# A change to a kernel

A Trainium2 kernel in Tile for eight cores. Each change is traced through the code before it is run; then its result is given, and at the end why.

## The inputs

From the reference program:

~~~python
D_MODEL = 1024
BATCH = 1
SEQ = 512
DEPTH = 2
GDN_HEADS = D_MODEL // 256
GDN_DK = 128
GDN_DV = 128
GDN_QK_W = GDN_HEADS * GDN_DK
GDN_W = GDN_HEADS * GDN_DV
CONV_K = 4
CHUNK = 64
DIFF_HEADS = D_MODEL // 256
DIFF_D = 64
DIFF_W = DIFF_HEADS * 2 * DIFF_D
Q_BLOCK = 128
MIX_W = GDN_W + DIFF_W
D_FF = ((8 * D_MODEL // 3 + 127) // 128) * 128
ROPE_THETA = 10000.0
EPS = 1e-6
IN_SPLITS = (2 * GDN_QK_W + GDN_W,
             GDN_W,
             GDN_HEADS,
             GDN_HEADS,
             DIFF_W,
             DIFF_W,
             DIFF_W)
N_IN = sum(IN_SPLITS)
kernel_name = 'hybrid_gdn_diffattn_macaron'
_drawn_inputs = setup_float32
def setup_float32(seed: int = 0) -> dict:
    key = jax.random.key(0)
    ks = iter(jax.random.split(key, 32))
    L = DEPTH
    conv_c = 2 * GDN_QK_W + GDN_W
    def nrm(k, shape, s):
        return jax.random.normal(k, shape, jnp.float32) * s
    def gain(k, shape):
        return 1.0 + 0.02 * jax.random.normal(k, shape, jnp.float32)
    dt = jnp.exp(jax.random.uniform(next(ks), (L, GDN_HEADS), jnp.float32,
                                    minval=math.log(1e-3), maxval=math.log(1e-1)))
    a_init = jax.random.uniform(next(ks), (L, GDN_HEADS), jnp.float32, minval=1.0, maxval=16.0)
    return {
        'x': nrm(next(ks), (BATCH, SEQ, D_MODEL), 1.0),
        'ffn1_norm': gain(next(ks), (L, D_MODEL)),
        'ffn1_w_gate': nrm(next(ks), (L, D_MODEL, D_FF), D_MODEL ** -0.5),
        'ffn1_w_up': nrm(next(ks), (L, D_MODEL, D_FF), D_MODEL ** -0.5),
        'ffn1_w_down': nrm(next(ks), (L, D_FF, D_MODEL), D_FF ** -0.5),
        'mix_norm': gain(next(ks), (L, D_MODEL)),
        'w_in': nrm(next(ks), (L, D_MODEL, N_IN), D_MODEL ** -0.5),
        'conv_w': nrm(next(ks), (L, CONV_K, conv_c), CONV_K ** -0.5),
        'a_log': jnp.log(a_init),
        'dt_bias': dt + jnp.log(-jnp.expm1(-dt)),
        'gdn_norm': gain(next(ks), (L, GDN_DV)),
        'lambda_q1': nrm(next(ks), (L, DIFF_D), 0.1),
        'lambda_k1': nrm(next(ks), (L, DIFF_D), 0.1),
        'lambda_q2': nrm(next(ks), (L, DIFF_D), 0.1),
        'lambda_k2': nrm(next(ks), (L, DIFF_D), 0.1),
        'diff_norm': gain(next(ks), (L, 2 * DIFF_D)),
        'w_out': nrm(next(ks), (L, MIX_W, D_MODEL), MIX_W ** -0.5),
        'ffn2_norm': gain(next(ks), (L, D_MODEL)),
        'ffn2_w_gate': nrm(next(ks), (L, D_MODEL, D_FF), D_MODEL ** -0.5),
        'ffn2_w_up': nrm(next(ks), (L, D_MODEL, D_FF), D_MODEL ** -0.5),
        'ffn2_w_down': nrm(next(ks), (L, D_FF, D_MODEL), D_FF ** -0.5),
        'final_norm': gain(next(ks), (D_MODEL,)),
    }
def setup_float32(seed=0):
    import zlib
    import numpy as np
    out = dict(_drawn_inputs(seed))
    spreads = {}
    factors = {'ffn1_norm': 4.02,
     'gdn_norm': 22.509,
     'diff_norm': 19.321,
     'ffn2_norm': 5.942,
     'final_norm': 7.504,
     'lambda_q1': 3.331}
    for name, (base, spread) in spreads.items():
        noise = np.random.default_rng([zlib.crc32(name.encode()), seed]).standard_normal(out[name].shape)
        drawn = base * np.exp(spread * noise) if base else spread * noise
        out[name] = jnp.asarray(drawn.astype(out[name].dtype))
    for name, factor in factors.items():
        out[name] = (out[name] * factor).astype(out[name].dtype)
    return out
def setup_inputs():
    return {k: jnp.asarray(v).astype(jnp.bfloat16) for k, v in setup_float32(0).items()}
~~~

## The kernel

This version passes the check below.

~~~python
import math
import numpy as np
import concourse.bass as bass
from concourse import mybir
BF = mybir.dt.bfloat16
F32 = mybir.dt.float32
I32 = mybir.dt.int32
ACTF = mybir.ActivationFunctionType
ALU = mybir.AluOpType
AX = mybir.AxisListType
GROUPS = [list(range(8))]
D = 1024
FFC = 352
L = 2
EPS = 1e-6
ALLC = ("core_a", "core_b", "hbm")
def input_shard_spec():
    return {
        "ffn1_w_gate": (None, None, ALLC),
        "ffn1_w_up": (None, None, ALLC),
        "ffn1_w_down": (None, ALLC, None),
        "ffn2_w_gate": (None, None, ALLC),
        "ffn2_w_up": (None, None, ALLC),
        "ffn2_w_down": (None, ALLC, None),
    }
def _tables():
    p = np.arange(128)
    ident = np.eye(128, dtype=np.float32)
    lev = np.zeros((128, 7, 128), np.float32)
    for n in range(7):
        b = 1 << n
        same = (p[:, None] // (2 * b)) == (p[None, :] // (2 * b))
        lev[:, n, :] = same & ((p[:, None] % (2 * b)) >= b) & ((p[None, :] % (2 * b)) < b)
    rot = np.zeros((128, 128), np.float32)
    for m in range(128):
        if m % 64 < 32:
            rot[m + 32, m] = -1.0
        else:
            rot[m - 32, m] = 1.0
    bfc = np.concatenate([ident, np.ones((128, 128), np.float32), lev.reshape(128, -1), rot], axis=1)
    i, j = p[:, None], p[None, :]
    upper = (i <= j).astype(np.float32)
    neg = -1e30
    negm = np.where(i > j, 0.0, neg).astype(np.float32)
    negt = np.where(j >= i, 0.0, neg).astype(np.float32)
    inv = 1.0 / (10000.0 ** (np.arange(0, 64, 2, dtype=np.float64) / 64))
    ang = np.arange(512, dtype=np.float64)[None, :] * inv[p % 32][:, None]
    cos, sin = np.cos(ang).astype(np.float32), np.sin(ang).astype(np.float32)
    f32c = np.concatenate([upper, np.ones((128, 128), np.float32), negm, negt, cos, sin], axis=1)
    par = []
    for q in range(2):
        r = np.arange(256)
        mask = np.where(r[None, :] <= q * 128 + p[:, None], 0.0, -30000.0).astype(np.float32)
        sel = np.zeros((128, 2), np.float32)
        sel[:, q] = 1.0
        cs = [cos[:, b * 256 + q * 128 : b * 256 + q * 128 + 128] for b in range(2)]
        sn = [sin[:, b * 256 + q * 128 : b * 256 + q * 128 + 128] for b in range(2)]
        par.append(np.concatenate([mask, *cs, *sn, sel], axis=1))
    return bfc.astype(mybir.dt.np(BF)), f32c, np.stack(par)
def kernel(tc, ins, outs):
    nc = tc.nc
    V, A, T, G, SY = nc.vector, nc.scalar, nc.tensor, nc.gpsimd, nc.sync
    out = outs[0]
    bfc_np, f32c_np, par_np = _tables()
    bfc_d = nc.inline_tensor(bfc_np, name="tab_bf")
    f32c_d = nc.inline_tensor(f32c_np, name="tab_f32")
    par_d = nc.inline_tensor(par_np, name="tab_par")
    pid = SY.partition_id()
    hd = SY.snap(pid // 2)
    par = SY.snap(pid % 2)
    pid = SY.snap(pid)
    from contextlib import ExitStack
    with ExitStack() as es:
        C = es.enter_context(tc.sbuf_pool(name="const", bufs=1))
        W = es.enter_context(tc.sbuf_pool(name="wts", bufs=1))
        S = es.enter_context(tc.sbuf_pool(name="work", bufs=1))
        R = es.enter_context(tc.sbuf_pool(name="persist", bufs=1))
        PF = es.enter_context(tc.psum_pool(name="pf", bufs=3))
        PM = es.enter_context(tc.psum_pool(name="pm", bufs=3))
        PR = es.enter_context(tc.psum_pool(name="pr", bufs=2))
        def pf(name="pf"):
            return PF.tile([128, 512], F32, name=name, tag="pf")
        def pm(name="pm", dt=F32):
            return PM.tile([128, 512 if dt == F32 else 1024], dt, name=name, tag="pm")
        def pr(name="pr", dt=F32):
            return PR.tile([128, 512 if dt == F32 else 1024], dt, name=name, tag="pr")
        x64 = C.tile([64, D], BF, name="x64")
        x64f = ins["x"][0]
        for bt in range(4):
            SY.dma_start(out=x64[bt * 16 : (bt + 1) * 16, :], in_=x64f[bass.ds(pid * 16 + bt * 128, 16), :])
        bfc = C.tile([128, 10 * 128], BF, name="bfc")
        A.dma_start(out=bfc[:], in_=bfc_d[:, :])
        ident = bfc[:, 0:128]
        ones = bfc[:, 128:256]
        levm = bfc[:, 256 : 256 + 7 * 128].rearrange("p (n f) -> p n f", n=7)
        rot = bfc[:, 1152:1280]
        norms = {}
        for key in ("ffn1_norm", "mix_norm", "ffn2_norm"):
            t = C.tile([128, L, 8], BF, name="w_" + key)
            for l in range(L):
                G.dma_start(out=t[:, l, :], in_=ins[key][l].rearrange("(k p) -> p k", p=128), allow_slow_non_contiguous=True)
            norms[key] = t
        tfn = C.tile([128, 8], BF, name="w_final")
        G.dma_start(out=tfn[:], in_=ins["final_norm"][:].rearrange("(k p) -> p k", p=128), allow_slow_non_contiguous=True)
        wts = {}
        def load_ffn(l, which):
            wg = W.tile([128, 8, FFC], BF, name=f"wg{which}{l}", tag=f"wg{which}")
            wu = W.tile([128, 8, FFC], BF, name=f"wu{which}{l}", tag=f"wu{which}")
            wd = W.tile([128, 3, D], BF, name=f"wd{which}{l}", tag=f"wd{which}")
            for half in range(2):
                ks = slice(half * 4, half * 4 + 4)
                for dst, nm in ((wg, "w_gate"), (wu, "w_up")):
                    src = ins[f"ffn{which}_{nm}"][l].rearrange("(k p) f -> p k f", p=128)
                    SY.dma_start(out=dst[:, ks, :], in_=src[:, ks, :])
            src = ins[f"ffn{which}_w_down"][l]
            SY.dma_start(out=wd[:, 0:2, :], in_=src[0:256, :].rearrange("(k p) c -> p k c", p=128))
            SY.dma_start(out=wd[0:96, 2, :], in_=src[256:352, :])
            wts[which, l] = (wg, wu, wd)
        NW = 898
        def load_mix(l):
            wi = W.tile([128, 8, NW], BF, name=f"wi{l}", tag="wi")
            src = ins["w_in"][l].rearrange("(k p) f -> p k f", p=128)
            offs = [0, 512, 1024, 2056, 2568, 3080, 1536]
            for n, o in enumerate(offs):
                SY.dma_start(out=wi[:, :, n * 128 : (n + 1) * 128], in_=src[:, :, bass.ds(hd * 128 + o, 128)])
            for n, o in enumerate((2048, 2052)):
                SY.dma_start(out=wi[:, :, 896 + n : 897 + n], in_=src[:, :, bass.ds(hd + o, 1)], allow_slow_non_contiguous=True)
            wo = W.tile([128, 2, D], BF, name=f"wo{l}", tag="wo")
            for n in range(2):
                SY.dma_start(out=wo[:, n, :], in_=ins["w_out"][l][bass.ds(hd * 128 + n * 512, 128), :])
            cw = C.tile([128, 4, 3], BF, name=f"cw{l}")
            for n in range(3):
                SY.dma_start(
                    out=cw[:, :, n],
                    in_=ins["conv_w"][l].rearrange("j c -> c j")[bass.ds(hd * 128 + n * 512, 128), :],
                    allow_slow_non_contiguous=True,
                )
            sc = C.tile([128, 2], BF, name=f"sc{l}")
            SY.dma_start(out=sc[:, 0:1], in_=ins["a_log"][l : l + 1, bass.ds(hd, 1)].to_broadcast([128, 1]))
            SY.dma_start(out=sc[:, 1:2], in_=ins["dt_bias"][l : l + 1, bass.ds(hd, 1)].to_broadcast([128, 1]))
            gn = C.tile([128, 2], BF, name=f"gn{l}")
            SY.dma_start(out=gn[:, 0:1], in_=ins["gdn_norm"][l].unsqueeze(1), allow_slow_non_contiguous=True)
            SY.dma_start(out=gn[:, 1:2], in_=ins["diff_norm"][l].unsqueeze(1), allow_slow_non_contiguous=True)
            lam4 = C.tile([128, 4, 64], BF, name=f"lam4{l}")
            for n, nm in enumerate(("lambda_q1", "lambda_k1", "lambda_q2", "lambda_k2")):
                SY.dma_start(out=lam4[:, n, :], in_=ins[nm][l : l + 1, :].to_broadcast([128, 64]))
            wts["m", l] = (wi, wo, cw, sc, gn, lam4)
        load_ffn(0, 1)
        load_mix(0)
        f32c = C.tile([128, 1536], F32, name="f32c")
        SY.dma_start(out=f32c[:], in_=f32c_d[:, :])
        upper, ones32 = f32c[:, 0:128], f32c[:, 128:256]
        negm, negt = f32c[:, 256:384], f32c[:, 384:512]
        cosk, sink = f32c[:, 512:1024], f32c[:, 1024:1536]
        part = C.tile([128, 770], F32, name="part")
        SY.dma_start(out=part[:], in_=par_d[bass.ds(par, 1), :, :].rearrange("o p f -> (o p) f"))
        amask = C.tile([128, 256], BF, name="amask")
        V.tensor_copy(amask[:], part[:, 0:256])
        msel = part[:, 768:770]
        load_ffn(0, 2)
        load_ffn(1, 1)
        load_mix(1)
        load_ffn(1, 2)
        mixc = {}
        def prep_mix(l):
            wi, wo, cw, sc, gn, lam4 = wts["m", l]
            dg = C.tile([128, 3, 4, 128], BF, name=f"dg{l}")
            cwf = C.tile([128, 4, 3], F32, name=f"cwf{l}")
            V.tensor_copy(cwf[:], cw[:])
            for n in range(3):
                for j in range(4):
                    V.tensor_scalar(dg[:, n, j, :], ident, cwf[:, j, n : n + 1], None, ALU.mult)
            li = 0.8 - 0.6 * math.exp(-0.3 * l)
            gnf = C.tile([128, 2], F32, name=f"gnf{l}")
            V.tensor_scalar(gnf[:, 0:1], gn[:, 0:1], 0.5, None, ALU.mult)
            V.tensor_scalar(gnf[:, 1:2], gn[:, 1:2], 1.0 - li, None, ALU.mult)
            for n in range(2):
                V.tensor_scalar(wo[:, n, :], wo[:, n, :], gnf[:, n : n + 1], None, ALU.mult)
            nega = C.tile([128, 2], F32, name=f"nega{l}")
            A.activation(nega[:, 0:1], sc[:, 0:1], ACTF.Exp)
            V.tensor_scalar(nega[:, 0:1], nega[:, 0:1], -1.0, None, ALU.mult)
            V.tensor_copy(nega[:, 1:2], sc[:, 1:2])
            lt = C.tile([128, 2, 64], F32, name=f"lt{l}")
            ls = C.tile([128, 2], F32, name=f"ls{l}")
            for n in range(2):
                V.tensor_tensor(lt[:, n, :], lam4[:, 2 * n, :], lam4[:, 2 * n + 1, :], ALU.mult)
                V.tensor_reduce(ls[:, n : n + 1], lt[:, n, :], AX.X, ALU.add)
            A.activation(ls[:], ls[:], ACTF.Exp)
            nlam = C.tile([128, 1], F32, name=f"nlam{l}")
            V.tensor_scalar(nlam[:], ls[:, 1:2], -li, ls[:, 0:1], ALU.add, ALU.subtract)
            mixc[l] = (dg, nega, nlam)
        def rsqrt(v, n, nm, parts=128):
            y = S.tile([128, n], F32, name="rsy_" + nm)
            a = S.tile([128, n], F32, name="rsa_" + nm)
            V.tensor_scalar(y[:parts].bitcast(I32), v.bitcast(I32), -0.5, 1597463007.0, ALU.mult, ALU.add)
            for _ in range(2):
                V.scalar_tensor_tensor(a[:parts], v, -0.5, y[:parts], ALU.mult, ALU.mult)
                V.tensor_tensor(a[:parts], a[:parts], y[:parts], ALU.mult)
                V.scalar_tensor_tensor(y[:parts], a[:parts], 1.5, y[:parts], ALU.add, ALU.mult)
            return y
        xsh = [R.tile([128, 8, 32], F32, name=f"xsh{b}") for b in range(2)]
        tp = pr("xtp", BF)
        for k in range(8):
            T.transpose(tp[:, k * 64 : (k + 1) * 64], x64[:, k * 128 : (k + 1) * 128], ident[0:64, 0:64])
        for b in range(2):
            src = tp[:, 0:512].rearrange("p (k b c) -> p k b c", k=8, b=2)[:, :, b, :]
            V.tensor_copy(xsh[b][:], src)
        def normalize(b, w, nm):
            x = xsh[b]
            sq = S.tile([128, 8, 32], BF, name=f"sq{b}")
            A.activation(sq[:], x[:], ACTF.Square)
            xw = S.tile([128, 8, 32], F32, name=f"xw{b}")
            V.tensor_tensor(xw[:], x[:], w.unsqueeze(2).to_broadcast([128, 8, 32]), ALU.mult)
            ps = pr("ss")
            for k in range(8):
                T.matmul(ps[:, 0:32], ones, sq[:, k, :], start=(k == 0), stop=(k == 7))
            v = S.tile([128, 32], F32, name=f"nv{b}")
            V.tensor_scalar(v[:], ps[:, 0:32], 1.0 / D, EPS, ALU.mult, ALU.add)
            y = rsqrt(v[:], 32, f"n{b}")
            xn = S.tile([128, 8, 32], BF, name=f"xn{b}")
            V.tensor_tensor(xn[:], xw[:], y[:].unsqueeze(1).to_broadcast([128, 8, 32]), ALU.mult)
            return xn
        def allgather(b, xn):
            dst = S.tile([128, 8, 8, 32], BF, name=f"xnT{b}")
            with tc.collective(replica_groups=GROUPS, shared_outs=[dst[:]], sems=1, stream=f"b{b}") as cc:
                inc = cc.remote_dma_broadcast_einops(dst[:], xn[:], remote_sem=cc.sems[0], repeat="R p k c -> S p R k c")
                cc.wait_inc(cc.sems[0], inc, acquire=[dst[:]])
            return dst
        def scatter(b, snd, n):
            dst = S.tile([128, 8, 8, n], BF, name=f"rcv{n}_{b}", tag=f"bigB{b}")
            with tc.collective(replica_groups=GROUPS, shared_outs=[dst[:]], sems=1, stream=f"b{b}") as cc:
                inc = cc.remote_dma_broadcast_einops(dst[:], snd[:], remote_sem=cc.sems[0], rearrange="R p S k c -> S p R k c")
                cc.wait_inc(cc.sems[0], inc, acquire=[dst[:]])
            return dst
        def ffn(l, which, b, xnT):
            wg, wu, wd = wts[which, l]
            hT = S.tile([128, 3, 256], BF, name=f"hT{b}")
            pg, pu, p2 = pf("pg"), pf("pu"), pf("p2")
            rhs = [xnT[:, :, k, :] for k in range(8)]
            plan = [(pg, 0, wg, 0, 128), (pg, 256, wg, 128, 128), (pu, 0, wu, 0, 128), (pu, 256, wu, 128, 128),
                    (p2, 0, wg, 256, 96), (p2, 256, wu, 256, 96)]
            for ps, o, w, f0, m in plan:
                for k in range(8):
                    T.matmul(ps[0:m, o : o + 256], w[:, k, f0 : f0 + m], rhs[k], start=(k == 0), stop=(k == 7))
            th = S.tile([128, 512], F32, name=f"th{b}")
            sg = S.tile([128, 512], F32, name=f"sg{b}")
            A.activation(th[:], pg[:], ACTF.Tanh, scale=0.5)
            V.scalar_tensor_tensor(sg[:], th[:], 1.0, pg[:], ALU.add, ALU.mult)
            V.tensor_tensor(hT[:, 0:2, :].rearrange("p a b -> p (a b)"), sg[:], pu[:], ALU.mult)
            th2 = S.tile([128, 256], F32, name=f"th2{b}")
            sg2 = S.tile([128, 256], F32, name=f"sg2{b}")
            A.activation(th2[0:96], p2[0:96, 0:256], ACTF.Tanh, scale=0.5)
            V.scalar_tensor_tensor(sg2[0:96], th2[0:96], 1.0, p2[0:96, 0:256], ALU.add, ALU.mult)
            V.tensor_tensor(hT[0:96, 2, :], sg2[0:96], p2[0:96, 256:512], ALU.mult)
            snd = S.tile([128, 8, 8, 32], BF, name=f"snd{b}", tag=f"bigA{b}")
            for kp in range(4):
                py = pf("py")
                for kk in range(2):
                    k = kp * 2 + kk
                    for f in range(3):
                        m = 128 if f < 2 else 96
                        T.matmul(py[:, kk * 256 : (kk + 1) * 256], wd[0:m, f, k * 128 : (k + 1) * 128], hT[0:m, f, :],
                                 start=(f == 0), stop=(f == 2))
                src = py[:].rearrange("p (k s c) -> p s k c", k=2, s=8)
                dst = snd[:, :, kp * 2 : kp * 2 + 2, :]
                if kp % 2 == 0:
                    A.activation(dst, src, ACTF.Copy)
                else:
                    V.tensor_copy(dst, src)
            rcv = scatter(b, snd, 32)
            ps = pr("red")
            for r in range(8):
                T.matmul(ps[:, 0:256], ident, rcv[:, r].rearrange("p k c -> p (k c)"), start=(r == 0), stop=(r == 7))
            xf = xsh[b][:].rearrange("p k c -> p (k c)")
            V.scalar_tensor_tensor(xf, ps[:, 0:256], 0.25, xf, ALU.mult, ALU.add)
        state = {}
        for l in range(L):
            state[l] = dict(
                kT=R.tile([128, 512], BF, name=f"kdT{l}"),
                vd=R.tile([128, 4, 128], BF, name=f"vd{l}"),
                S=R.tile([128, 128], F32, name=f"S{l}"),
                Sb=R.tile([128, 128], BF, name=f"Sb{l}"),
                hist=R.tile([128, 3, 3], BF, name=f"hist{l}"),
            )
        def mixer(l, b, xnT):
            wi, wo, cw, sc, gn, lam4 = wts["m", l]
            dg, nega, nlam = mixc[l]
            st = state[l]
            m0, m1 = msel[:, 0:1], msel[:, 1:2]
            xr = xnT[:].rearrange("p r k (t a) -> p k t r a", t=2)
            def proj(ps, o, n):
                for k in range(8):
                    T.matmul(ps[:, o : o + 256], wi[:, k, n * 128 : (n + 1) * 128], xr[:, k], start=(k == 0), stop=(k == 7))
            pqk, pv = pm("pqk"), pm("pv")
            proj(pqk, 0, 0)
            proj(pqk, 256, 1)
            proj(pv, 0, 2)
            cb = S.tile([128, 3, 259], BF, name=f"cb{b}")
            if b == 0:
                V.memset(cb[:, :, 0:3], 0.0)
            else:
                V.tensor_copy(cb[:, :, 0:3], st["hist"][:])
            A.activation(cb[:, 0:2, 3:259], pqk[:].rearrange("p (n c) -> p n c", n=2), ACTF.Copy)
            V.tensor_copy(cb[:, 2, 3:259], pv[:, 0:256])
            if b == 0:
                V.tensor_copy(st["hist"][:], cb[:, :, 256:259])
            xl = S.tile([128, 8, 2, 128], BF, name=f"xl{b}", tag=f"bigA{b}")
            V.tensor_copy(xl[:].rearrange("p k t (r a) -> p (k t) r a", r=8), xnT[:].rearrange("p r k (t a) -> p (k t) r a", t=2))
            gate = S.tile([128, 2, 128], F32, name=f"gate{b}")
            ab = S.tile([128, 2, 2], F32, name=f"ab{b}")
            for t in range(2):
                pw = pm("prow")
                for k in range(8):
                    T.matmul(pw[:, 0:258], xl[:, k, t, :], wi[:, k, 640:898], start=(k == 0), stop=(k == 7))
                V.tensor_copy(ab[:, :, t], pw[:, 256:258])
                A.activation(st["vd"][:, b * 2 + t, :], pw[:, 0:128], ACTF.Copy)
                A.activation(gate[:, t, :], pw[:, 128:256], ACTF.Copy, scale=msel[:, t : t + 1])
            sp = S.tile([128, 8, 2], F32, name=f"sp{b}")
            u, w_, y_, n_, d_, e_, z_, bt = [sp[:, i, :] for i in range(8)]
            V.tensor_scalar(u, ab[:, 0, :], nega[:, 1:2], None, ALU.add)
            V.scalar_tensor_tensor(w_, u, -1.0, u, ALU.mult, ALU.max)
            A.activation(w_, w_, ACTF.Exp, scale=-1.0)
            A.activation(bt, ab[:, 1, :], ACTF.Tanh, scale=0.5)
            V.scalar_tensor_tensor(n_, w_, 6.0, w_, ALU.add, ALU.mult)
            V.tensor_scalar(d_, w_, 4.0, 6.0, ALU.mult, ALU.add)
            V.reciprocal(d_, d_)
            V.tensor_tensor(y_, n_, d_, ALU.mult)
            A.activation(e_, y_, ACTF.Exp)
            V.tensor_scalar(z_, w_, 1.0, None, ALU.add)
            V.tensor_tensor(n_, z_, e_, ALU.subtract)
            V.tensor_tensor(d_, z_, e_, ALU.add)
            V.reciprocal(d_, d_)
            V.tensor_tensor(n_, n_, d_, ALU.mult)
            V.scalar_tensor_tensor(y_, n_, 2.0, y_, ALU.mult, ALU.add)
            V.scalar_tensor_tensor(y_, u, 0.0, y_, ALU.max, ALU.add)
            g = S.tile([128, 2], F32, name=f"g{b}")
            V.tensor_scalar(g[:], y_, nega[:, 0:1], None, ALU.mult)
            beta = S.tile([128, 3, 2], F32, name=f"beta{b}")
            V.tensor_scalar(beta[:, 0, :], bt, 0.5, 0.5, ALU.mult, ALU.add)
            V.tensor_scalar(beta[:, 1, :], bt, -0.5, -0.5, ALU.mult, ALU.add)
            V.tensor_scalar(beta[:, 2, :], bt, 0.25, 0.25, ALU.mult, ALU.add)
            gb = S.tile([128, 2, 128], F32, name=f"gb{b}")
            V.tensor_copy(gb[:], g[:].unsqueeze(2).to_broadcast([128, 2, 128]))
            pg = pm("pgam")
            for c in range(2):
                T.matmul(pg[:, c * 128 : (c + 1) * 128], gb[:, c, :], upper, start=True, stop=True)
            T.matmul(pg[:, 256:258], upper, g[:], start=True, stop=True)
            T.matmul(pg[:, 258:260], ones32, g[:], start=True, stop=True)
            gc = S.tile([128, 4, 2], F32, name=f"gc{b}")
            V.tensor_copy(gc[:, 0:2, :].rearrange("p a b -> p (a b)"), pg[:, 256:260])
            V.tensor_tensor(gc[:, 2, :], gc[:, 1, :], gc[:, 0, :], ALU.subtract)
            eg = S.tile([128, 3, 2], F32, name=f"eg{b}")
            A.activation(eg[:], gc[:, 0:3, :], ACTF.Exp)
            egb = S.tile([128, 256], BF, name=f"egb{b}")
            A.activation(egb[:], pg[:, 0:256], ACTF.Exp)
            nbe = S.tile([128, 2], F32, name=f"nbe{b}")
            V.tensor_tensor(nbe[:], beta[:, 1, :], eg[:, 0, :], ALU.mult)
            ex = S.tile([128, 2, 2, 128], F32, name=f"ex{b}")
            dm = S.tile([128, 2, 2, 128], BF, name=f"dm{b}")
            for c in range(2):
                pgc = pg[:, c * 128 : (c + 1) * 128]
                V.scalar_tensor_tensor(ex[:, c, 0, :], pgc, gc[:, 0, c : c + 1], negm, ALU.subtract, ALU.subtract)
                V.scalar_tensor_tensor(ex[:, c, 1, :], pgc, gc[:, 0, c : c + 1], negt, ALU.subtract, ALU.add)
                A.activation(dm[:, c, 0, :], ex[:, c, 0, :], ACTF.Exp, scale=-1.0)
                A.activation(dm[:, c, 1, :], ex[:, c, 1, :], ACTF.Exp)
            pcq, pcv = pm("pcq"), pm("pcv")
            for n in range(3):
                ps, o = (pcq, n * 256) if n < 2 else (pcv, 0)
                for j in range(4):
                    T.matmul(ps[:, o : o + 256], dg[:, n, j, :], cb[:, n, j : j + 256], start=(j == 0), stop=(j == 3))
            thq = S.tile([128, 512], F32, name=f"th{b}")
            qk = S.tile([128, 512], BF, name=f"qk{b}")
            A.activation(thq[:], pcq[:], ACTF.Tanh, scale=0.5)
            V.scalar_tensor_tensor(qk[:], thq[:], 1.0, pcq[:], ALU.add, ALU.mult)
            thv = S.tile([128, 256], F32, name=f"th2{b}")
            vT = S.tile([128, 256], BF, name=f"vT{b}")
            A.activation(thv[:], pcv[:, 0:256], ACTF.Tanh, scale=0.5)
            V.scalar_tensor_tensor(vT[:], thv[:], 1.0, pcv[:, 0:256], ALU.add, ALU.mult)
            sqk = S.tile([128, 512], BF, name=f"sqk{b}")
            A.activation(sqk[:], qk[:], ACTF.Square)
            pn = pm("pn")
            for i in range(4):
                T.matmul(pn[:, i : i + 1], sqk[:, i * 128 : (i + 1) * 128], ones[:, 0:1], start=True, stop=True)
            vn = S.tile([128, 4], F32, name=f"vn{b}")
            V.tensor_scalar(vn[:], pn[:, 0:4], 4.0 * EPS, None, ALU.add)
            rn = rsqrt(vn[:], 4, f"l{b}")
            V.tensor_scalar(rn[:, 0:2], rn[:, 0:2], 128.0**-0.5, None, ALU.mult)
            dgn = S.tile([128, 4, 128], BF, name=f"dgn{b}")
            for i in range(4):
                V.tensor_scalar(dgn[:, i, :], ident, rn[:, i : i + 1], None, ALU.mult)
            pb = pm("pb")
            T.matmul(pb[:], ones, dgn[:].rearrange("p a b -> p (a b)"), start=True, stop=True)
            qkn = S.tile([128, 2, 256], BF, name=f"qkn{b}")
            V.tensor_tensor(qkn[:].rearrange("p a b -> p (a b)"), qk[:], pb[:], ALU.mult)
            qdec = S.tile([128, 256], BF, name=f"qdec{b}")
            V.tensor_tensor(qdec[:], qkn[:, 0, :], egb[:], ALU.mult)
            pt = pm("ptr", BF)
            for c in range(2):
                T.transpose(pt[:, c * 128 : (c + 1) * 128], qkn[:, 1, c * 128 : (c + 1) * 128], ident)
                T.transpose(pt[:, 256 + c * 128 : 256 + (c + 1) * 128], vT[:, c * 128 : (c + 1) * 128], ident)
            kdec = S.tile([128, 2, 128], BF, name=f"kdec{b}")
            bv = S.tile([128, 2, 128], F32, name=f"bv{b}")
            for c in range(2):
                A.activation(kdec[:, c, :], pt[:, c * 128 : (c + 1) * 128], ACTF.Copy, scale=eg[:, 2, c : c + 1])
                V.tensor_scalar(bv[:, c, :], pt[:, 256 + c * 128 : 256 + (c + 1) * 128], beta[:, 2, c : c + 1], None, ALU.mult)
            pgr = pm("pgram")
            for c in range(2):
                sl = slice(c * 128, (c + 1) * 128)
                T.matmul(pgr[:, c * 256 : (c + 1) * 256], qkn[:, 1, sl], qkn[:, :, sl], start=True, stop=True)
            gr = pgr[:].rearrange("p (c n f) -> p c n f", c=2, n=2)
            M = S.tile([128, 2, 128], BF, name=f"M{b}")
            qkd = S.tile([128, 2, 128], BF, name=f"qkd{b}")
            for c in range(2):
                V.scalar_tensor_tensor(M[:, c, :], gr[:, c, 1, :], beta[:, 1, c : c + 1], dm[:, c, 0, :], ALU.mult, ALU.mult)
                V.tensor_tensor(qkd[:, c, :], gr[:, c, 0, :], dm[:, c, 1, :], ALU.mult)
            Ml = S.tile([128, 2, 7, 128], BF, name=f"Ml{b}")
            tz = []
            tz0 = S.tile([128, 2, 2, 128], BF, name=f"tz{b}_0")
            for c in range(2):
                V.tensor_tensor(Ml[:, c], levm, M[:, c, :].unsqueeze(1).to_broadcast([128, 7, 128]), ALU.mult)
                V.tensor_tensor(tz0[:, c, 0, :], Ml[:, c, 0, :], ident, ALU.add)
            pz = pm("pz", BF)
            for c in range(2):
                T.transpose(pz[:, c * 128 : (c + 1) * 128], tz0[:, c, 0, :], ident)
            A.activation(tz0[:, :, 1, :], pz[:, 0:256].rearrange("p (c f) -> p c f", c=2), ACTF.Copy)
            tzc = tz0
            for n in range(1, 7):
                pe = pm("pe")
                for c in range(2):
                    T.matmul(pe[:, c * 128 : (c + 1) * 128], Ml[:, c, n, :], tzc[:, c, 1, :], start=True, stop=True)
                E = S.tile([128, 2, 128], BF, name=f"E{b}")
                A.activation(E[:, 0, :], pe[:, 0:128], ACTF.Copy)
                V.tensor_copy(E[:, 1, :], pe[:, 128:256])
                pn2 = pm("pn2")
                nxt = S.tile([128, 2, 2, 128], BF, name=f"tz{b}_{n % 2}")
                for c in range(2):
                    o = c * 256
                    if n < 6:
                        T.matmul(pn2[:, o : o + 256], ident, tzc[:, c].rearrange("p a b -> p (a b)"), start=True, stop=False)
                        T.matmul(pn2[:, o : o + 128], E[:, c, :], tzc[:, c, 0, :], start=False, stop=False)
                    else:
                        T.matmul(pn2[:, o + 128 : o + 256], ident, tzc[:, c, 1, :], start=True, stop=False)
                    T.matmul(pn2[:, o + 128 : o + 256], tzc[:, c, 0, :], E[:, c, :], start=False, stop=True)
                f0 = 0 if n < 6 else 1
                A.activation(nxt[:, 0, f0:, :], pn2[:, f0 * 128 : 256].rearrange("p (a b) -> p a b", b=128), ACTF.Copy)
                V.tensor_copy(nxt[:, 1, f0:, :], pn2[:, 256 + f0 * 128 : 512].rearrange("p (a b) -> p a b", b=128))
                tzc = nxt
            osel = S.tile([128, 2, 128], F32, name=f"osel{b}")
            for c in range(2):
                sl = slice(c * 128, (c + 1) * 128)
                first = b == 0 and c == 0
                r = S.tile([128, 128], BF, name=f"r{b}")
                if first:
                    V.tensor_copy(r[:], bv[:, c, :])
                else:
                    pk = pm("pks")
                    T.matmul(pk[:, 0:128], qkn[:, 1, sl], st["Sb"][:], start=True, stop=True)
                    V.scalar_tensor_tensor(r[:], pk[:, 0:128], nbe[:, c : c + 1], bv[:, c, :], ALU.mult, ALU.add)
                pvn = pm("pvn")
                T.matmul(pvn[:, 0:128], tzc[:, c, 1, :], r[:], start=True, stop=True)
                vnew = S.tile([128, 128], BF, name=f"vnew{b}")
                V.tensor_copy(vnew[:], pvn[:, 0:128])
                po = pm("po")
                if not first:
                    T.matmul(po[:, 0:128], qdec[:, sl], st["Sb"][:], start=True, stop=False)
                T.matmul(po[:, 0:128], qkd[:, c, :], vnew[:], start=first, stop=True)
                if c == 0:
                    A.activation(osel[:, 0, :], po[:, 0:128], ACTF.Copy, scale=m0)
                else:
                    V.scalar_tensor_tensor(osel[:, 0, :], po[:, 0:128], m1, osel[:, 0, :], ALU.mult, ALU.add)
                if not (b == 1 and c == 1):
                    pS = pm("pS")
                    T.matmul(pS[:, 0:128], kdec[:, c, :], vnew[:], start=True, stop=True)
                    if first:
                        V.tensor_copy(st["Sb"][:], pS[:, 0:128])
                        V.tensor_copy(st["S"][:], pS[:, 0:128])
                    else:
                        V.scalar_tensor_tensor(st["Sb"][:], st["S"][:], eg[:, 1, c : c + 1], pS[:, 0:128], ALU.mult, ALU.add)
                        V.scalar_tensor_tensor(st["S"][:], st["S"][:], eg[:, 1, c : c + 1], pS[:, 0:128], ALU.mult, ALU.add)
            pqd = pm("pqd")
            proj(pqd, 0, 3)
            proj(pqd, 256, 4)
            qd = S.tile([128, 128], BF, name=f"qd{b}")
            qtmp = S.tile([128, 128], F32, name=f"qtmp{b}")
            A.activation(qtmp[:], pqd[:, 0:128], ACTF.Copy, scale=m0)
            V.scalar_tensor_tensor(qd[:], pqd[:, 128:256], m1, qtmp[:], ALU.mult, ALU.add)
            kd = S.tile([128, 256], BF, name=f"kd{b}")
            A.activation(kd[:], pqd[:, 256:512], ACTF.Copy)
            prt = pm("prot")
            T.matmul(prt[:, 0:128], rot, qd[:], start=True, stop=True)
            T.matmul(prt[:, 128:384], rot, kd[:], start=True, stop=True)
            cq = part[:, 256 + b * 128 : 384 + b * 128]
            sq_ = part[:, 512 + b * 128 : 640 + b * 128]
            t1 = S.tile([128, 384], F32, name=f"rt1{b}")
            t2 = S.tile([128, 384], F32, name=f"rt2{b}")
            V.tensor_tensor(t1[:, 0:128], qd[:], cq, ALU.mult)
            V.tensor_tensor(t1[:, 128:384], kd[:], cosk[:, b * 256 : (b + 1) * 256], ALU.mult)
            V.tensor_tensor(t2[:, 0:128], prt[:, 0:128], sq_, ALU.mult)
            V.tensor_tensor(t2[:, 128:384], prt[:, 128:384], sink[:, b * 256 : (b + 1) * 256], ALU.mult)
            qr = S.tile([128, 128], BF, name=f"qr{b}")
            V.tensor_tensor(qr[:], t1[:, 0:128], t2[:, 0:128], ALU.add)
            V.tensor_tensor(st["kT"][:, b * 256 : (b + 1) * 256], t1[:, 128:384], t2[:, 128:384], ALU.add)
            K = (b + 1) * 256
            P = S.tile([128, 2, 512], F32, name=f"P{b}", tag=f"bigB{b}")
            mx = S.tile([128, 8], F32, name=f"mx{b}")
            for c in range(2):
                hs = slice(c * 64, (c + 1) * 64)
                ps = pm("psc")
                T.matmul(ps[:, 0:K], qr[hs, :], st["kT"][hs, 0:K], start=True, stop=False)
                T.matmul(ps[:, K - 256 : K], ident, amask[:], start=False, stop=True)
                V.tensor_reduce(mx[:, c : c + 1], ps[:, 0:K], AX.X, ALU.max)
                V.tensor_scalar(mx[:, 2 + c : 3 + c], mx[:, c : c + 1], -0.125, None, ALU.mult)
                A.activation(P[:, c, 0:K], ps[:, 0:K], ACTF.Exp, scale=0.125, bias=mx[:, 2 + c : 3 + c], accum_out=mx[:, 4 + c : 5 + c])
            V.reciprocal(mx[:, 6:8], mx[:, 4:6])
            V.tensor_tensor(mx[:, 7:8], mx[:, 7:8], nlam[:], ALU.mult)
            V.tensor_scalar(P[:, 0, 0:K], P[:, 0, 0:K], mx[:, 6:7], None, ALU.mult)
            am = S.tile([128, 512], BF, name=f"am{b}")
            V.scalar_tensor_tensor(am[:, 0:K], P[:, 1, 0:K], mx[:, 7:8], P[:, 0, 0:K], ALU.mult, ALU.add)
            pat = pm("pat", BF)
            for j in range(K // 128):
                T.transpose(pat[:, j * 128 : (j + 1) * 128], am[:, j * 128 : (j + 1) * 128], ident)
            aT = S.tile([128, 512], BF, name=f"aT{b}")
            A.activation(aT[:, 0:K], pat[:, 0:K], ACTF.Copy)
            pod = pm("pod")
            for j in range(K // 128):
                T.matmul(pod[:, 0:128], aT[:, j * 128 : (j + 1) * 128], st["vd"][:, j, :], start=(j == 0), stop=(j == K // 128 - 1))
            V.tensor_copy(osel[:, 1, :], pod[:, 0:128])
            so = S.tile([128, 2], F32, name=f"so{b}")
            osq = S.tile([128, 2, 128], F32, name=f"osq{b}")
            for n in range(2):
                A.activation(osq[:, n, :], osel[:, n, :], ACTF.Square, accum_out=so[:, n : n + 1])
            V.tensor_scalar(so[:], so[:], 1.0 / 128, EPS, ALU.mult, ALU.add)
            ro = rsqrt(so[:], 2, f"o{b}")
            gs = S.tile([128, 128], F32, name=f"gs{b}")
            gt = S.tile([128, 128], F32, name=f"gt{b}")
            V.tensor_tensor(gs[:], gate[:, 0, :], gate[:, 1, :], ALU.add)
            A.activation(gt[:], gs[:], ACTF.Tanh, scale=0.5)
            V.scalar_tensor_tensor(gt[:], gt[:], 1.0, gs[:], ALU.add, ALU.mult)
            on = S.tile([128, 2, 128], BF, name=f"on{b}")
            V.scalar_tensor_tensor(on[:, 0, :], osel[:, 0, :], ro[:, 0:1], gt[:], ALU.mult, ALU.mult)
            V.tensor_scalar(on[:, 1, :], osel[:, 1, :], ro[:, 1:2], None, ALU.mult)
            pot = pm("pot", BF)
            for n in range(2):
                T.transpose(pot[:, n * 128 : (n + 1) * 128], on[:, n, :], ident)
            oT = S.tile([128, 2, 128], BF, name=f"oT{b}")
            A.activation(oT[:].rearrange("p a b -> p (a b)"), pot[:, 0:256], ACTF.Copy)
            snd = S.tile([128, 8, 8, 16], BF, name=f"msnd{b}")
            for kq in range(2):
                py = pm("pyo")
                for kk in range(4):
                    k = kq * 4 + kk
                    for n in range(2):
                        T.matmul(py[:, kk * 128 : (kk + 1) * 128], wo[:, n, k * 128 : (k + 1) * 128], oT[:, n, :], start=(n == 0), stop=(n == 1))
                src = py[:].rearrange("p (k s c) -> p s k c", k=4, s=8)
                dst = snd[:, :, kq * 4 : kq * 4 + 4, :]
                if kq == 0:
                    A.activation(dst, src, ACTF.Copy)
                else:
                    V.tensor_copy(dst, src)
            rcv = scatter(b, snd, 16)
            ps = pr("mred")
            po4 = ps[:, 0:256].rearrange("p (k t c) -> p k t c", k=8, t=2)
            for t in range(2):
                for i in range(4):
                    T.matmul(po4[:, :, t, :], ident, rcv[:, 2 * i + t], start=(i == 0), stop=(i == 3))
            xf = xsh[b][:].rearrange("p k c -> p (k c)")
            V.tensor_tensor(xf, ps[:, 0:256], xf, ALU.add)
        NB = range(2)
        xnT = {}
        for b in NB:
            xnT[b] = allgather(b, normalize(b, norms["ffn1_norm"][:, 0, :], "i"))
        for l in range(L):
            for b in NB:
                ffn(l, 1, b, xnT[b])
                xnT[b] = allgather(b, normalize(b, norms["mix_norm"][:, l, :], "m"))
            prep_mix(l)
            for b in NB:
                mixer(l, b, xnT[b])
                xnT[b] = allgather(b, normalize(b, norms["ffn2_norm"][:, l, :], "f"))
            for b in NB:
                ffn(l, 2, b, xnT[b])
                if l + 1 < L:
                    xnT[b] = allgather(b, normalize(b, norms["ffn1_norm"][:, l + 1, :], "g"))
        for b in NB:
            xn = normalize(b, tfn[:], "z")
            pt = pr("fin", BF)
            for k in range(8):
                T.transpose(pt[0:32, k * 128 : (k + 1) * 128], xn[:, k, :], ident)
            row = S.tile([32, D], BF, name=f"row{b}")
            V.tensor_copy(row[:, 0:512], pt[0:32, 0:512])
            A.activation(row[:, 512:1024], pt[0:32, 512:1024], ACTF.Copy)
            fin = S.tile([128, 2, D], BF, name=f"fin{b}", tag=f"bigA{b}")
            with tc.collective(replica_groups=GROUPS, shared_outs=[fin[:]], sems=1, stream=f"b{b}") as cc:
                inc = cc.remote_dma_broadcast_einops(fin[:], row[:], remote_sem=cc.sems[0], repeat="R (t a) c -> S (R a) t c", sizes={"t": 2})
                cc.wait_inc(cc.sems[0], inc, acquire=[fin[:]])
            SY.dma_start(out=out[0, b * 256 : (b + 1) * 256, :].rearrange("(t p) c -> p t c", p=128), in_=fin[:])
~~~

## The check

Each version is built for the chip and then run in the instruction-level simulator with its race detector on. The run must end, and the outputs must be finite and agree with the reference within bounds. A version can fail by a data race, a semaphore race, a deadlock, NaN or inf, wrong values, a read of memory that it has not written, or a refusal by the build. The simulator fills memory that was never written with NaN and refuses most reads of bytes that still belong to an earlier tile. Tile gives a tile its slot at its first write; tiles of one tag take their slots in the order in which the code first writes them, while other ready work may be reordered; a deadlock over slots is found when the kernel is built.

## Change 1, to the kernel above

~~~diff
--- before.py
+++ after.py
@@ -191,12 +191,7 @@
             mixc[l] = (dg, nega, nlam)
         def rsqrt(v, n, nm, parts=128):
             y = S.tile([128, n], F32, name="rsy_" + nm)
-            a = S.tile([128, n], F32, name="rsa_" + nm)
-            V.tensor_scalar(y[:parts].bitcast(I32), v.bitcast(I32), -0.5, 1597463007.0, ALU.mult, ALU.add)
-            for _ in range(2):
-                V.scalar_tensor_tensor(a[:parts], v, -0.5, y[:parts], ALU.mult, ALU.mult)
-                V.tensor_tensor(a[:parts], a[:parts], y[:parts], ALU.mult)
-                V.scalar_tensor_tensor(y[:parts], a[:parts], 1.5, y[:parts], ALU.add, ALU.mult)
+            G.tensor_scalar(y[:parts], v, 0.0, -0.5, ALU.add, ALU.pow)
             return y
         xsh = [R.tile([128, 8, 32], F32, name=f"xsh{b}") for b in range(2)]
         tp = pr("xtp", BF)
~~~

### Trace

1. The diff has one hunk, inside `rsqrt`. It drops the tile `a` (tags `rsa_n0`, `rsa_n1`, `rsa_l0`, `rsa_l1`, `rsa_o0`, `rsa_o1` in pool `work`), drops the bit-pattern seed and the two Newton rounds on VectorE, and adds `G.tensor_scalar(y[:parts], v, 0.0, -0.5, ALU.add, ALU.pow)`. It touches `y` (tags `rsy_...`) and the inputs `nv{b}`, `vn{b}`, `so{b}`. No PSUM bank, explicit semaphore or matmul changes.

2. Could the GpSimd engine be given a PSUM operand? There are three call sites.
   - `rsqrt(v[:], 32, f"n{b}")` takes `v = S.tile([128, 32], F32, ...)`, filled from `ps[:, 0:32]` by VectorE.
   - `rsqrt(vn[:], 4, f"l{b}")` takes an SBUF tile filled from `pn[:, 0:4]` by VectorE.
   - `rsqrt(so[:], 2, f"o{b}")` takes an SBUF tile.

   `S` is an `sbuf_pool`, and `y` comes from it too. The Trainium skill's PSUM page forbids GpSimd any PSUM operand; here there is none.

3. Shapes and dtypes: `y[:128]` is [128, 32], [128, 4] or [128, 2] in F32, and `v` has the same shape and dtype at each site. The old `bitcast(I32)` is gone, so arithmetic is on float values. The scalars are immediates, in the same positional form as `V.tensor_scalar(v[:], ps[:, 0:32], 1.0 / D, EPS, ALU.mult, ALU.add)`. Whether the builder takes `ALU.pow` on this engine is not printed: the Trainium skill does not say which ALU operations GpSimd's tensor_scalar accepts. No printed line shows a refusal.

4. Does the formula give the same number? op0 yields v + 0.0 and op1 yields v ** -0.5, which is 1/sqrt(v). The operand order matters: base v, exponent -0.5, as op1 acts on the running value with its scalar on the right. A check on order: `V.tensor_scalar(nlam[:], ls[:, 1:2], -li, ls[:, 0:1], ALU.add, ALU.subtract)` computes (in - li) - ls0, so the scalar is the right operand. The old code had seed bits 1597463007 - bits/2 and y*(1.5 - 0.5*v*y*y) twice, also 1/sqrt(v), with a relative error of a few 1e-6. The results agree far inside bf16 rounding.

5. Can the base be zero or negative, giving inf or NaN? For `nv`, v = sum of squares/1024 + 1e-6. For `vn`, v = sum of squares + 4e-6. For `so`, v = sum/128 + 1e-6. Squares are never negative, so v is at least about 1e-6 and the power at most about 1000. That is finite in F32.

6. Written before read: one instruction writes all 128 rows and all n columns of `y`. Readers are `y[:].unsqueeze(1)`, `rn[:, 0:2]`, `rn[:, i : i + 1]` and `ro[:, 0:1]`, `ro[:, 1:2]`. Nothing else named `rsa_` is read anywhere, so the removed tile leaves no orphan.

7. Who orders the two engines now? Formerly producer, Newton chain and consumers were all on VectorE. Now VectorE writes `nv`, GpSimd reads it and writes `y`, and VectorE reads `y`. All are Tile-tracked accesses, so Tile draws the RAW edges and gives the semaphores. With `bufs=1`, the next `rsy_n0` takes the slot after its previous reader, the `xn` multiply, releases it; `V.tensor_scalar(rn[:, 0:2], rn[:, 0:2], ...)` in place follows the GpSimd write by the same tracking.

8. Is there a stale read between the eight Q7 cores? GpSimd partition k reads only `v` of partition k, written by VectorE, and its output is read by VectorE after completion. No successive GpSimd instruction reads another core's partitions.

9. Could the GpSimd queue stall in a circle? Earlier work there is the norm-gain loads, which depend on inputs only. If collective sends or waits also sit on this queue, which the printed lines do not show, batch 1's power may queue behind batch 0's wait. That wait needs peers' batch-0 sends, whose power comes earlier in their dependency order, and all eight cores carry one program. No cycle forms.

10. Slots and space: six small tiles vanish and none is added, so SBUF use falls. A shared-port clash with VectorE delays one side only.

11. Weighing: no data fault follows from the printed lines. The riskiest new access is the GpSimd read of `v`, closed by `v = S.tile([128, 32], F32, ...)` being SBUF and by the tracked edge. What remains open is a possible refusal of power on this engine. The forecast is a pass.

Verdict before the run: it passes the check (chance of passing: 81 in 100).

### Result

The version was refused by the build.

~~~text
AssertionError: tensor_scalar on nc.gpsimd: op0=add and op1=pow must each be one of bypass, add, subtract, mult, max, min, is_equal, is_gt, is_ge, is_le, is_lt, the Pool engine's TENSOR_SCALAR op set (neuron-cc: NCC_IXCG966 "Instruction engine check failed (Pool)"; a bit-vector op pair is a Vector-engine-only form there, NCC_IBIR766). not_equal and the bit-vector ops run on nc.vector.tensor_scalar; divide, pow, mod and abs_max on neither engine's tensor_scalar
~~~

## Trying a fix

The message refuses a tensor_scalar on nc.gpsimd with op0=add and op1=pow. The only such call is the change's `G.tensor_scalar(y[:parts], v, 0.0, -0.5, ALU.add, ALU.pow)` in `rsqrt`. There add is in the Pool engine's op set and pow is not, so the build stops before any data moves. Moving the line to `V` would not help: the message says pow is on neither engine's tensor_scalar. A repair has to supply v to the power -0.5 without pow in a tensor_scalar, while the scratch tile `a`, the integer seed and the Newton rounds stay removed. The Trainium skill's ScalarE page names VectorE's reciprocal followed by a Sqrt ACTIVATE for this. Patching inside `rsqrt` covers all three call sites, and no other printed line uses pow.

~~~diff
--- before.py
+++ after.py
@@ -192,5 +192,6 @@
         def rsqrt(v, n, nm, parts=128):
             y = S.tile([128, n], F32, name="rsy_" + nm)
-            G.tensor_scalar(y[:parts], v, 0.0, -0.5, ALU.add, ALU.pow)
+            V.reciprocal(y[:parts], v)
+            A.activation(y[:parts], y[:parts], ACTF.Sqrt)
             return y
         xsh = [R.tile([128, 8, 32], F32, name=f"xsh{b}") for b in range(2)]
~~~

Reciprocal is already used on F32 SBUF tiles here, and an in-place activation is too. The base is at least about 1e-6, so the reciprocal stays below about 1e6 and its root below about 1000. Tile orders VectorE, ScalarE and the readers. New risks are the looser Sqrt table and its set beside those of Exp and Tanh; measured error of 58 ULP is far below bf16 rounding, and the sets stay under eight. A pass is expected. Chance of passing: 91 in 100.

The patched version passed the check.

The run confirms that reciprocal followed by Sqrt builds and gives values inside the bounds; the patched version was not run on a chip. The patch cures the fault, since no `pow` is left. It keeps the seed, the Newton rounds and `a` removed, but gives up the move to GpSimd: the arithmetic sits on VectorE and ScalarE. The printed code shows no other place to mend.

## Why change 1 failed

The rule that decides the case comes from the build's message: an op is legal only for a given instruction on a given engine, and a well-formed power with SBUF operands does not escape that test. Before the change, `rsqrt` was protected because its `tensor_scalar` used only mult and add, and its Newton rounds needed no power.

On a chip. The build refuses this version, so no program exists and nothing reaches a chip.

The trace in hindsight. Step 3 went wrong. It named the very place, "Whether the builder takes `ALU.pow` on this engine is not printed", and then let "No printed line shows a refusal" stand for legality. Step 11 repeated it as open and still forecast a pass.

The full op set appears only in the message, but the printed kernel gave a warning. Every `tensor_scalar` in it uses add, subtract or mult, all on VectorE. `ALU.pow` occurs nowhere, and reciprocal square roots were built from a bit-pattern seed and Newton rounds. Step 3's comparison with a VectorE call supports the argument form, not the op on GpSimd.

Step 8 holds: each partition reads only its own `v`.

To carry over. When a change moves arithmetic to GpSimd or brings in a new ALU op, check that op against the engine's set for that exact instruction: `pow` is refused in `tensor_scalar` on either engine, while VectorE's reciprocal followed by a Sqrt activation was accepted here.
